# A change to a kernel

A Trainium2 kernel in raw Bass. Each change is traced through the code before it is run; then its result is given, and at the end why.

## The inputs

From the reference program:

~~~python
D_MODEL = 1024
BATCH = 1
SEQ = 512
DEPTH = 1
N_HEADS = 16
HEAD_DIM = 64
N_KV = 4
GROUP = N_HEADS // N_KV
ROPE_DIM = HEAD_DIM // 4
ROPE_THETA = 500000.0
CMP_BLOCK = 32
CMP_STRIDE = 16
CMP_HIDDEN = 4 * HEAD_DIM
SEL_BLOCK = 64
SEL_TOPK = 16
WINDOW = 512
Q_BLOCK = 128
CONV_DIM = D_MODEL
CONV_WIDTH = 31
D_FF = ((8 * D_MODEL // 3 + 255) // 256) * 256
EPS = 1e-6
SPLIT_SIZES = [N_HEADS * HEAD_DIM] + [N_KV * HEAD_DIM] * 6 + [3 * N_HEADS, CONV_DIM, CONV_DIM, D_MODEL, D_MODEL]
IN_COLS = sum(SPLIT_SIZES)
_first_inputs = first_inputs
_narrow_inputs = first_inputs
POOL_WINDOWS = (2, 4, 8, 16)
N_POOL_GROUPS = 4
POOL_WIDTH = D_MODEL // 2
POOL_GROUP = POOL_WIDTH // N_POOL_GROUPS
POOL_OUT_GROUP = D_MODEL // N_POOL_GROUPS
DN_HEADS = 8
DN_HEAD_DIM = 128
DN_WIDTH = DN_HEADS * DN_HEAD_DIM
CONV_K = 4
CHUNK = 64
D_FF_2 = 4 * D_MODEL
PLE_DIM = 256
LN_EPS = 1e-5
RMS_EPS = 1e-6
L2_EPS = 1e-6
DEEPNORM_ALPHA = (2.0 * DEPTH) ** 0.25
QKV_WIDTH = 3 * DN_WIDTH
def setup_inputs(seed=0):
    out = dict(first_inputs(seed))
    for name, value in second_inputs(seed + 1).items():
        if name != "x":
            out[name + "_2"] = value
    for name, value in third_inputs(seed + 2).items():
        if name != "x":
            out[name + "_3"] = value
    return out
def setup_inputs(seed=0):
    import zlib
    import numpy as np
    out = dict(_drawn_inputs(seed))
    spreads = {}
    factors = {'g_mix_3': 2.69, 'g_pe_3': 19.821, 'sinks_3': 4.763, 'rel_bias_3': 4.497}
    for name, (base, spread) in spreads.items():
        noise = np.random.default_rng([zlib.crc32(name.encode()), seed]).standard_normal(out[name].shape)
        drawn = base * np.exp(spread * noise) if base else spread * noise
        out[name] = __import__('jax').numpy.asarray(drawn.astype(out[name].dtype))
    for name, factor in factors.items():
        out[name] = (out[name] * factor).astype(out[name].dtype)
    return out
~~~

## The kernel

This version passes the check below. Parts that the changes do not touch are left out, as marked.

~~~python
import math
from contextlib import ExitStack
import numpy as np
import concourse.bass as bass
from concourse import mybir
F32 = mybir.dt.float32
F32R = mybir.dt.float32r
I32 = mybir.dt.int32
ALU = mybir.AluOpType
ACT = mybir.ActivationFunctionType
AX = mybir.AxisListType
P = 128
S = 512
D = 1024
KT = D // P
TT = S // P
NH, DH, NKV = 16, 64, 4
GROUP = NH // NKV
TAPS = 31
ROPED = [12, 13, 10, 11, 8, 9, 0, 1, 2, 3, 4, 5, 6, 7]
SWAPS = ((2, 3, 4), (5, 6, 7), (8, 9), (10, 11), (12, 13))
NCMP = 31
# ... lines 23 to 35 left out
    first, count, n = {}, {}, 0
# ... lines 37 to 41 left out
def places(*named):
    at, n = {}, 0
    for name, k in named:
        at[name] = n
        n += k
    return at, n
COLS = {
# ... lines 49 to 54 left out
CONSTS = {
# ... lines 56 to 64 left out
def constants():
    c = np.zeros((3, P, N_CONSTS), np.float32)
    def put(block, name, a):
        a = np.asarray(a, np.float32).reshape(P, -1)
        at = CONSTS[block][0][name]
# ... lines 70 to 85 left out
    first = (m % 2 == 1) & (k == m - 1)
# ... lines 87 to 99 left out
def build(nc, t, out, blocks=(1, 2, 3)):
    ctx = ExitStack()
    FIRST, COUNT, LAST, n_units = plan(blocks)
    with ctx:
        def sb(name, shape, dt=F32):
            return ctx.enter_context(nc.sbuf_tensor(name, shape, dt))
        def sem(name):
            return ctx.enter_context(nc.semaphore(name))
        psum = ctx.enter_context(nc.psum_tensor("bank", [P, 8 * 512], F32))
        bank = [psum[:, 512 * i:512 * i + 512] for i in range(8)]
# ... lines 110 to 112 left out
        X = sb("X", [P, KT, S])
        with nc.sbuf_tensor("act_f", [P, 4 * KT * S], F32) as act_f:
# ... lines 115 to 122 stand in the diff
        cst = sb("cst", [P, N_CONSTS])
# ... lines 124 to 130 stand in the diff
            return cols[:, bass.ds(COLS[block][0][name] + i, n)]
        def const(block, name, n=1, i=0):
# ... lines 133 to 145 stand in the diff
            at[0] += n
            assert at[0] <= BIG, at[0]
            return big[:, a:a + n]
# ... lines 149 to 165 stand in the diff
        CW2V = region(2 * DH).rearrange("p (c d) -> p c d", c=2)
        CST = region(4)
        CMP_FACTOR = region(8).rearrange("p (b q) -> p b q", b=2)
        MX = region(16).rearrange("p (b k) -> p b k", b=2)
        SUMS = region(8).rearrange("p (b k) -> p b k", b=4)
        FACTOR = region(2)
        HID = stat.rearrange("p a t -> p (a t)")[:, 0:4 * 124].rearrange("p (m c n) -> p m c n", m=2, c=2)
        at[0] = 0
        PAD = 3
        QKV = region(24 * (S + PAD)).rearrange("p (c t) -> p c t", t=S + PAD)
# ... lines 176 to 181 left out
        U_POOL = region(4 * (S + 16)).rearrange("p (c t) -> p c t", t=S + 16)
        WIN = region(2 * (S + 16)).rearrange("p (c t) -> p c t", t=S + 16)
        BA = region(TT * 16).rearrange("p (q c) -> p q c", q=TT)
        at[0] = after_heads
# ... lines 186 to 190 left out
        UM, ATT, KG = ([tile4(), tile4()] for _ in range(3))
        VNEW, RHS, ST = region(P), region(P), region(P)
        XM, EG = stat[:, 0].rearrange("p (q n) -> p q n", q=TT), stat[:, 1]
        VB = tmp[:, 2:4].rearrange("p b (q n) -> p b q n", q=TT)
        spare = act_f[:, 2 * KT * S:].rearrange("p (b c t) -> p b c t", b=2, t=S)[:, :, 4:8]
# ... lines 196 to 202 stand in the diff
        BIAS = region(8 * 256).rearrange("p (h n) -> p h n", h=8)
        LS = region(8 * S).rearrange("p (b a t) -> p b a t", b=2, a=TT)
        BIAS_T = LS[:, 1].rearrange("p a t -> p (a t)").rearrange("p (h n) -> p h n", h=8)
        SC = region(2 * S).rearrange("p (b n k) -> p b n k", b=2, n=2)
        P3 = SC.rearrange("p b n k -> p b (n k)")
        PTB = region(S).rearrange("p (n k) -> p n k", n=2)
        SW = region(16).rearrange("p (x b n) -> p x b n", x=4, b=2)
# ... lines 210 to 220 left out
        params_in, consts_in = sem("params_in"), sem("consts_in")
        x_in = sem("x_in")
        w_loaded = [sem("w_loaded_even"), sem("w_loaded_odd")]
        w_hi_ready, w_lo_ready = sem("w_hi_ready"), sem("w_lo_ready")
        mm_done = sem("mm_done")
        act_read, dve_read = sem("act_read"), sem("dve_read")
        sq_ready, sq_summed, mean_ready = sem("sq_ready"), sem("sq_summed"), sem("mean_ready")
        sq_added, x_summed = sem("sq_added"), sem("x_summed")
        var_ready, rstd_ready, centered = sem("var_ready"), sem("rstd_ready"), sem("centered")
        full_made, hi_made, lo_made = sem("full_made"), sem("hi_made"), sem("lo_made")
# ... lines 231 to 243 stand in the diff
        sw_qk, sw_kept, sw_neg, sw_exp, sw_scaled, sw_tr, sw_pt, sw_pv, masks_made_3, later_added, pads_zero_3, gates_open = (
            sem(n) for n in ("sw_qk", "sw_kept", "sw_neg", "sw_exp", "sw_scaled", "sw_tr", "sw_pt", "sw_pv", "masks_made_3",
                             "later_added", "pads_zero_3", "gates_open"))
        rel_in, rel_fill, bias_sum, bias_kept, bias_out, bias_in, kb_in, bias_turned, bias_placed = (
            sem(n) for n in ("rel_in", "rel_fill", "bias_sum", "bias_kept", "bias_out", "bias_in", "kb_in",
                             "bias_turned", "bias_placed"))
        pooled_mm, z_gate, gated_2, relu_made, p_in, x_added = (
            sem(n) for n in ("pooled_mm", "z_gate", "gated_2", "relu_made", "p_in", "x_added"))
        rope_sin, o_read, normed = sem("rope_sin"), sem("o_read"), sem("normed")
        masks_made = sem("masks_made")
        gate_scaled, proj_done, proj_kept = sem("gate_scaled"), sem("proj_done"), sem("proj_kept")
        tok_tr, tok_kept = sem("tok_tr"), sem("tok_kept")
        chunk_ready = sem("chunk_ready")
        window_step, pooled, conv4_tap, conv4_done, silu_done, pool_scaled = (
            sem(n) for n in ("window_step", "pooled", "conv4_tap", "conv4_done", "silu_done", "pool_scaled"))
        l2_sq, l2_sum, lr_done = (sem(n) for n in ("l2_sq", "l2_sum", "lr_done"))
        beta_made, sp_in, sp_log, dec_ready, gc_sum, gc_kept, rows_made, rows_tr, rows_kept, decays, rows_out = (
            sem(n) for n in ("beta_made", "sp_in", "sp_log", "dec_ready", "gc_sum", "gc_kept", "rows_made", "rows_tr", "rows_kept",
                             "decays", "rows_out"))
        rows_in = [sem("rows_in_even"), sem("rows_in_odd")]
# ... lines 264 to 279 left out
        def _(sp):
# ... lines 281 to 288 left out
        def _(pool):
# ... lines 290 to 299 left out
            def decay_arguments(h):
                rows = RB[:, h % 2].rearrange("p x (q n) -> p x q n", q=TT)
# ... lines 302 to 318 left out
            else:
                heads, end = FIRST["pool_w"], FIRST["pool_w"] + 18
# ... lines 321 to 346 left out
        def _(a):
            c = Count()
            def link(ins):
                ins.then_inc(act_step, 1)
                a.wait_ge(act_step, c.add("step"))
# ... lines 352 to 361 left out
            def split_hi(U, u):
                a.wait_ge(w_loaded[u], (U - u) * 8 + 16)
                a.wait_ge(mm_done, U - 1)
                a.copy(w_hi[:, u].rearrange("p k n -> p (k n)"), raw[:, u]).then_inc(w_hi_ready, 1)
# ... lines 366 to 495 left out
            def block_1():
# ... lines 497 to 504 left out
                a.activation(COS, COS, ACT.Sin, bias=const(1, "half_pi"), scale=-1.0).then_inc(rope_table, 1)
                gated("conv_gate", ACT.Sigmoid)
                def keep_qk(i, u, U, s):
                    a.wait_ge(mm_done, U + 1)
                    a.copy(QK[:, bass.ds(2 * i + u, 1), :].rearrange("p a t -> p (a t)"), bank[s][:]).then_inc(act_read, 1)
                loop("qk", keep_qk)
                c.add("read", 16)
                def pairs_of_positions():
                    a.wait_ge(roped, 2)
                    for m in range(2):
                        for g in range(NKV):
# ... lines 516 to 527 stand in the diff
                tables(SILU)
                for k in range(8):
                    U = FIRST["compress"] + k
                    split_hi(U + 1, (U + 1) % 2)
                    if k % 2:
# ... lines 533 to 547 stand in the diff
                a.wait_ge(blocks_made, 4)
                def keep_gate(p, at):
                    a.wait_ge(mm_done, FA + p + 1)
# ... lines 551 to 556 stand in the diff
                    tables(SILU)
                    for k in range(first, end):
                        a.wait_ge(centered, base + KT + k + 1)
                        if k >= 2:
                            a.wait_ge(lo_made, KT + k - 1)
                        a.activation(tmp[:, k % 2], Z_OUT[:, k], ACT.Silu, bias=col(1, "conv_nb", k),
                                     scale=col(1, "conv_ng", k)).then_inc(full_made, 1)
                def exps(n):
                    b, kw = n % 2, (n % 4 + 1) * P
                    a.wait_ge(neg_ready, n + 1)
                    if n >= 2:
                        a.wait_ge(tr_done, n - 1)
# ... lines 569 to 575 stand in the diff
                    a.wait_ge(tr_done, n + 1)
                    if n >= 2:
                        a.wait_ge(pv_done, n - 1)
                    kw = (qt + 1) * P
                    for j in range(2):
                        a.copy(PT[:, n % 2, j, 0:kw], bank[6 * j][:, 0:kw]).then_inc(pt_act, 1)
                    if qt == 0:
                        a.copy(PCT[:, h % 2, 0:3 * P], bank[0][:, P:4 * P])
                        a.copy(PCT[:, h % 2, 3 * P:4 * P], bank[6][:, P:2 * P]).then_inc(c_kept, 1)
                def compressed_exp(h):
                    a.wait_ge(c_shifted, h + 1)
                    a.activation(PC[:, :, 0:NCMP], PC[:, :, 0:NCMP], ACT.Exp, scale=0.125).then_inc(c_exp, 1)
                compressed_exp(0)
                for n in range(NH * TT + 1):
# ... lines 590 to 593 left out
                    if n % 8 == 2 and n // 8 < 6:
                        split_hi(FA + 3 + n // 8, (FA + 3 + n // 8) % 2)
# ... lines 596 to 598 left out
                        keep_pt(n - 1)
                a.wait_ge(lo_made, KT)
# ... lines 601 to 617 stand in the diff
                    if k == 7:
                        silus(4, 8, base)
                c.add("centered", 2 * KT)
                c.add("read", 8)
                def residual_back(i, u, U, s):
                    if u == 1:
                        a.wait_ge(merged, 2 * i + 1)
                        a.dma_start(X[:, bass.ds(2 * i, 1), :], t["x"][:, bass.ds(2 * i, 1), :]).then_inc(x_back, 16)
                loop("conv_out", residual_back)
                a.wait_ge(merged, 8)
                a.dma_start(X[:, 1:KT:2], t["x"][:, 1:KT:2]).then_inc(x_back, 16)
# ... lines 629 to 647 left out
            def block_2():
# ... lines 649 to 677 left out
                for k in range(24):
# ... lines 679 to 684 left out
                    if k == 22:
                        tables(LOG_EXP)
                        a.wait_ge(l2_sum, 16)
                        a.activation(HT[:, 5:7].rearrange("p x q h -> p (x q h)"), bank[5][:, 0:64], ACT.Ln,
                                     bias=const(2, "eps")).then_inc(lr_done, 1)
# ... lines 690 to 708 left out
                def decay(h):
                    a.wait_ge(rb_masked, h + 1)
                    to = RB[:, h % 2, 0:2].rearrange("p x t -> p (x t)")
# ... lines 712 to 833 left out
            def block_3():
# ... lines 835 to 847 left out
                for k in range(12):
# ... lines 849 to 851 left out
                    if 4 <= k < 8:
                        for h in range(2):
                            rows = slice(h * DH, h * DH + DH)
# ... lines 855 to 864 left out
                for g in range(2):
                    rows = slice(g * DH, g * DH + DH)
# ... lines 867 to 899 left out
                def window_pt(w):
# ... lines 901 to 903 left out
                    lo = P if w % 2 == 0 else 0
# ... lines 905 to 955 left out
        def _(v):
            c = Count()
            def link(ins):
                ins.then_inc(dve_step, 1)
                v.wait_ge(dve_step, c.add("step"))
# ... lines 961 to 1061 left out
            def scaled_operands(name, dst):
                first, n = FIRST[name], COUNT[name] // 2
                reads, used, made = c["act_read"], c["dve_read"], c["made"]
                with v.Fori(0, n) as i:
                    v.wait_ge(mm_done, first + 2 * i + 1)
                    v.tensor_tensor(tmp[:, 2], bank[first % 2][:], stat[:, 1], ALU.mult).then_inc(gate_scaled, 1)
                    v.wait_ge(mm_done, first + 2 * i + 2)
                    v.wait_ge(lo_made, made + i)
                    v.tensor_tensor(tmp[:, 3], bank[(first + 1) % 2][:], stat[:, 1], ALU.mult).then_inc(dve_read, 1)
# ... lines 1071 to 1074 left out
                    hi = HI[dst][:, bass.ds(i, 1), :].rearrange("p a t -> p (a t)")
                    lo = LO[dst][:, bass.ds(i, 1), :].rearrange("p a t -> p (a t)")
                    v.tensor_copy(hi, tmp[:, 3]).then_inc(hi_made, 1)
                    v.wait_ge(hi_made, made + i + 1)
                    v.tensor_tensor(lo, tmp[:, 3], hi.bitcast(F32), ALU.subtract).then_inc(lo_made, 1)
                c.add("act_read", n)
                c.add("dve_read", n)
                c.add("full", n)
# ... lines 1083 to 1089 stand in the diff
                link(v.tensor_copy(ang, tmp[:, 3].bitcast(I32)))
                link(v.tensor_scalar(ang, ang, const(1, "freq"), None, ALU.mult))
                link(v.tensor_scalar(turns, ang, 1.0 / (2 * np.pi), None, ALU.mult))
# ... lines 1093 to 1105 left out
                def conv_taps(first, end, acc_of):
                    for n in range(first, end):
                        i, j, b = n // (2 * TAPS), n % (2 * TAPS) // 2, n % 2
                        k = 2 * i + b
                        src, acc, w = Z[:, k, j:j + S], acc_of(b), col(1, "conv_w", TAPS * k + j)
                        if j:
                            v.wait_ge(conv_tap, 2 * (TAPS - 1) * i + 2 * j + b - 1)
                        else:
                            v.wait_ge(dve_read, k + 1)
                            if i:
                                v.wait_ge(conv_done, 2 * i + b - 1)
                        if j == 0:
                            v.tensor_scalar(acc, src, w, col(1, "conv_b", k), ALU.mult, ALU.add).then_inc(conv_tap, 1)
                        elif j < TAPS - 1:
# ... lines 1120 to 1126 stand in the diff
                    if i == 1:
                        v.wait_ge(pad_cleared, 1)
                    if 1 <= i < KT - 1:
                        conv_taps(PER_GATE * (i - 1), PER_GATE * i, in_psum)
                c.add("dve_read", 8)
                conv_taps(PER_GATE * (KT - 2), EARLY, in_psum)
                v.wait_ge(rope_table, 3)
                link(v.tensor_scalar(SIN, SIN, const(1, "rope_s"), None, ALU.mult))
                def blocks_with_positions(m):
                    full = tmp[:, 2:4].rearrange("p a t -> p (a t)")[:, 0:8 * 124]
                    v.wait_ge(pair_keys_in, 16 * 16)
                    for half in range(2):
# ... lines 1139 to 1145 left out
                        hi = HI[B].rearrange("p c t -> p (c t)")[:, at_c:at_c + 8 * 124]
                        lo = LO[B].rearrange("p c t -> p (c t)")[:, at_c:at_c + 8 * 124]
                        link(v.tensor_copy(hi, full))
                        v.tensor_tensor(lo, full, hi.bitcast(F32), ALU.subtract).then_inc(blocks_made, 1)
                        v.wait_ge(blocks_made, 2 * m + half + 1)
                for k, chunk in enumerate(ROPED):
                    v.wait_ge(swapped, k + 1)
                    v.tensor_tensor(tmp[:, k % 2], bank[2 + k % 2][:], SIN, ALU.mult).then_inc(rope_sin, 1)
                    link(v.tensor_tensor(QK[:, chunk], QK[:, chunk], COS, ALU.mult))
                    v.wait_ge(rope_sin, k + 1)
                    v.tensor_tensor(QK[:, chunk], QK[:, chunk], tmp[:, k % 2], ALU.add).then_inc(roped, 1)
                    if k == 7:
# ... lines 1158 to 1178 stand in the diff
                    o = bank[7][:, (n % 2) * 256:(n % 2) * 256 + 3 * DH].rearrange("p (x d) -> p x d", x=3)
                    to = O_TOK[:, h // 2 % 2, qt, (h % 2) * DH:(h % 2) * DH + DH]
                    v.wait_ge(exp_done, 2 * n + 2)
                    link(v.reciprocal(FACTOR, SUMS[:, n % 4, :]))
                    link(v.tensor_tensor(FACTOR, FACTOR, V_TOK[:, 4, qt, NH + h:h + 2 * NH + 1:NH], ALU.mult))
                    v.wait_ge(pv_done, n + 1)
                    link(v.tensor_scalar(to, o[:, 0], FACTOR[:, 0:1], None, ALU.mult))
                    link(v.scalar_tensor_tensor(to, o[:, 1], FACTOR[:, 1:2], to, ALU.mult, ALU.add))
                    v.scalar_tensor_tensor(to, o[:, 2], CMP_FACTOR[:, h % 2, qt:qt + 1], to, ALU.mult, ALU.add).then_inc(combined, 1)
                def per_row(x):
# ... lines 1189 to 1195 stand in the diff
                    v.tensor_tensor(PC[:, :, 0:NCMP], sc, per_row(CST), ALU.subtract).then_inc(c_shifted, 1)
                def compressed_sum(h):
                    to = CMP_FACTOR[:, h % 2]
                    v.wait_ge(c_exp, h + 1)
                    link(v.tensor_reduce(to, PC[:, :, 0:NCMP], AX.X, ALU.add))
                    link(v.reciprocal(to, to))
                    link(v.tensor_tensor(to, to, V_TOK[:, 4, :, h:h + 1].rearrange("p q a -> p (q a)"), ALU.mult))
                def keep_heads(hp):
                    v.wait_ge(o_turned, hp + 1)
                    v.tensor_copy(TURNED[:, hp], bank[3]).then_inc(o_read, 1)
                N = NH * TT
                v.wait_ge(pads_zero, 3)
                compressed_shift(0)
                for n in range(N + 3):
# ... lines 1210 to 1214 left out
                        compressed_sum(0)
                    if n % 4 == 2 and n // 4 + 1 < NH:
# ... lines 1217 to 1224 stand in the diff
                v.wait_ge(o_read, 8)
                v.wait_ge(conv_done, KT)
# ... lines 1227 to 1230 left out
                for k in range(KT):
                    v.tensor_tensor(Z_OUT[:, k], Z_OUT[:, k], stat[:, 1], ALU.mult).then_inc(centered, 1)
                split(KT, lambda k, to: None, B)
                v.wait_ge(act_read, reads + 8)
                v.wait_ge(attn_gate_open, 8)
                first, made, used = FIRST["conv_out"], c["made"], c["dve_read"]
                with v.Fori(0, 4) as i:
                    for u in range(2):
                        n = 2 * i + u
                        z = Z[:, bass.ds(n, 1), TAPS - 1:].rearrange("p a t -> p (a t)")
                        hi = HI[A][:, bass.ds(n, 1), :].rearrange("p a t -> p (a t)")
                        lo = LO[A][:, bass.ds(n, 1), :].rearrange("p a t -> p (a t)")
                        g = GA[:, bass.ds(n, 1), :].rearrange("p a t -> p (a t)")
                        v.tensor_tensor(g, g, TURNED[:, bass.ds(n, 1), :].rearrange("p a t -> p (a t)"), ALU.mult).then_inc(attn_gated, 1)
# ... lines 1245 to 1285 left out
            def squared_relu(name, dst, scaled=False):
# ... lines 1287 to 1289 left out
                with v.Fori(0, 4) as i:
                    for u in range(2):
# ... lines 1292 to 1306 left out
                        hi = HI[dst][:, bass.ds(n, 1), :].rearrange("p a t -> p (a t)")
                        lo = LO[dst][:, bass.ds(n, 1), :].rearrange("p a t -> p (a t)")
# ... lines 1309 to 1315 left out
            def block_2():
# ... lines 1317 to 1326 left out
                for g in range(4):
                    v.wait_ge(act_read, reads + g + 1)
                    src = U_POOL[:, g]
                    w = 1
                    for r in range(g + 1):
                        dst = WIN[:, r % 2]
                        link(v.tensor_tensor(dst[:, 16:], src[:, 16:], src[:, 16 - w:16 - w + S], ALU.add))
                        src, w = dst, 2 * w
# ... lines 1335 to 1357 left out
                def conv4(i):
                    v.wait_ge(act_read, reads + 5 + 2 * i + 2)
                    for j in range(4):
                        for b in range(2):
                            k = 2 * i + b
                            src = QKV[:, k, j:j + S]
# ... lines 1364 to 1489 left out
                with v.Fori(0, 4) as i:
                    for u in range(2):
# ... lines 1492 to 1494 left out
                        hi = HI[B][:, bass.ds(n, 1), :].rearrange("p a t -> p (a t)")
                        lo = LO[B][:, bass.ds(n, 1), :].rearrange("p a t -> p (a t)")
# ... lines 1497 to 1657 left out
        def _(pe):
# ... lines 1659 to 1666 left out
            def mean():
                pe.wait_ge(x_summed, c.add("x_summed", KT - 1))
                pe.matmul(bank[6][:], ones, stat[:, 0], start=True, stop=True).then_inc(mean_ready, 1)
# ... lines 1670 to 1754 left out
            def block_1():
# ... lines 1756 to 1769 left out
                for k in range(8):
# ... lines 1771 to 1774 left out
                    for kt in range(KT):
                        at_c = 2048 * m + (8 * half + kt) * 124
                        hi = HI[B].rearrange("p c t -> p (c t)")[:, at_c:at_c + 124]
                        lo = LO[B].rearrange("p c t -> p (c t)")[:, at_c:at_c + 124]
# ... lines 1779 to 1786 left out
                for g in range(NKV):
                    for mt in range(2):
                        ins = pe.matmul(bank[7][0:NCMP, g * DH:(g + 1) * DH], HID[:, 1, mt, g * NCMP:(g + 1) * NCMP], CW2V[:, mt],
                                        start=mt == 0, stop=mt == 1)
                ins.then_inc(cmp_sum, 1)
                FA = FIRST["attn_gate"]
                banks_free()
                for p in range(2):
                    unit(FA + p, (FA + p) % 2, A)
# ... lines 1796 to 1824 stand in the diff
                    if k == 0:
                        pe.wait_ge(w_lo_ready, U + 1)
# ... lines 1827 to 1830 left out
                def transposes(n):
                    h, qt, b = n // 4, n % 4, n % 2
# ... lines 1833 to 1835 left out
                    if qt == 0:
                        pe.wait_ge(c_exp, h + 1)
                        for q in range(TT):
                            to = bank[0][:, P + q * P:2 * P + q * P] if q < 3 else bank[6][:, P:2 * P]
# ... lines 1840 to 1846 left out
                def values(n):
                    h, qt, b = n // 4, n % 4, n % 2
# ... lines 1849 to 1851 left out
                    if n:
                        pe.wait_ge(combined, n)
                    o = bank[7][:, b * 256:b * 256 + 3 * DH].rearrange("p (x d) -> p x d", x=3)
                    for j in range(2):
                        for k in range(qt + 1):
                            pe.matmul(o[:, j], PT[:, b, j, k * P:k * P + P],
                                      V_TOK[:, 2 * j + g // 2, k, (g % 2) * DH:(g % 2) * DH + DH], start=k == 0, stop=k == qt)
                    pe.matmul(o[:, 2], PCT[:, h % 2, qt * P:qt * P + P], VC_T[:, g * DH:(g + 1) * DH],
                              start=True, stop=True).then_inc(pv_done, 1)
                def turn_heads(hp):
                    pe.wait_ge(combined, 8 * hp + 8)
                    for q in range(TT):
                        ins = pe.transpose(bank[3][:, q * P:q * P + P], O_TOK[:, hp % 2, q], ident)
# ... lines 1865 to 1873 stand in the diff
                    if n < N:
                        scores(n)
# ... lines 1876 to 1883 left out
                    if n >= 2:
                        values(n - 2)
# ... lines 1886 to 1898 stand in the diff
                single("attn_out", dve_read, A, fresh=True)
                for q in range(3):
# ... lines 1901 to 1952 left out
            def block_2():
# ... lines 1954 to 1958 left out
                def length_squares(k):
                    pe.wait_ge(l2_sq, k + 1)
                    for q in range(TT):
                        at = k // 8 * 32 + q * 8 + k % 8
# ... lines 1963 to 2134 left out
            def block_3():
# ... lines 2136 to 2161 left out
                def suffix(m):
# ... lines 2163 to 2165 left out
                    ins = pe.matmul(o[:, 0:w], const(3, "minus_sum", 128), LS[:, h % 2, st, 0:w], start=False, stop=st == 3,
                                    skip_group_check=True)
# ... lines 2168 to 2173 left out
                def values(m):
# ... lines 2175 to 2178 left out
                    pe.matmul(bank[5][:, st * P:], VP[:, h, st], tmp[:, m % 4, 0:S - P * st], start=m % 8 == 0, stop=m % 8 == 7,
                              skip_group_check=True).then_inc(pv3_done, 1)
# ... lines 2181 to 2282 left out
    q, kc, vc, ks, vs, kw, vw, ng, ua, ub, ga, gc = [units(w[:, a:b]) for a, b in zip(edges[:-1], edges[1:])]
# ... lines 2284 to 2314 left out
        at = COLS[block][0][name] + i
# ... lines 2316 to 2368 left out
~~~

## The check

Each version is built for the chip and then run in the instruction-level simulator with its race detector on. The run must end, and the outputs must be finite and agree with the reference within bounds. A version can fail by a data race, a semaphore race, a deadlock, NaN or inf, wrong values, a read of memory that it has not written, or a refusal by the build. The simulator fills memory that was never written with NaN and refuses most reads of bytes that still belong to an earlier tile.

## Change 1, to the kernel above

~~~diff
--- before.py
+++ after.py
@@ -115,8 +115,9 @@
             pass
         act = sb("act", [P, 2, 2, KT, S], F32R)
         BIG = 21616
-        MASKS = 2 * P + TT * NCMP
-        with nc.sbuf_tensor("mask_r", [P, MASKS + 4 * S], F32R) as mask_r:
+        NC2 = NCMP + 1
+        MASKS = 3 * P + TT * NC2 + 2 * NKV * NC2
+        with nc.sbuf_tensor("big_r", [P, BIG], F32R) as big_r:
             pass
         big = sb("big", [P, BIG])
         cols = sb("cols", [P, N_COLS])
@@ -124,7 +125,7 @@
         tmp = sb("tmp", [P, 4, S])
         stat = sb("stat", [P, 2, S])
         HI, LO = (act[:, 0, 0], act[:, 1, 0]), (act[:, 0, 1], act[:, 1, 1])
-        EMB = mask_r[:, MASKS:].rearrange("p (x c t) -> p x c t", x=2, t=S)
+        EMB = big_r[:, 2 * P:2 * P + 4 * S].rearrange("p (x c t) -> p x c t", x=2, t=S)
         HI, LO = HI + (EMB[:, 0],), LO + (EMB[:, 1],)
         A, B, E = 0, 1, 2
         def col(block, name, i=0, n=1):
@@ -133,13 +134,19 @@
             at = CONSTS[block][0][name] + i
             return cst[:, at:at + n]
         ident, ones = const(1, "ident", 128), const(1, "ones", 128)
-        IDENT_R, CAUSAL_R, CMP_MASK_R = mask_r[:, 0:P], mask_r[:, P:2 * P], mask_r[:, 2 * P:MASKS]
-        def keys_padded(branch, parity, g):
-            return act[:, 1, branch, 4 * parity + g].bitcast(F32)
+        IDENT_R, CAUSAL_R, CAUSAL_2R = big_r[:, 0:P], big_r[:, P:2 * P], big_r[:, P:3 * P]
+        CMP_MASK_R = big_r[:, 3 * P:3 * P + TT * NC2]
+        KC_R = big_r[:, 3 * P + TT * NC2:MASKS].rearrange("p (x g n) -> p x g n", x=2, g=NKV)
+        KEYS = act[:, 1].rearrange("p x c t -> p (x c t)").rearrange("p (g x n) -> p g x n", g=NKV, x=2)
+        def key_half(g, x, branch, half):
+            return KEYS[half * DH:half * DH + DH, g, x].rearrange("p (k j c) -> p k j c", j=2, c=P)[:, :, branch]
         def score_tile(n):
             kw = (n % 4 + 1) * P
-            step = kw if kw <= 256 else 512
-            return psum[:, 1024 + 1024 * (n % 2):][:, 0:2 * step].rearrange("p (j k) -> p j k", j=2)[:, :, 0:kw]
+            return psum[:, 1024 + 1024 * (n % 2):][:, 0:2 * kw]
+        def score_branches(n):
+            return score_tile(n).rearrange("p (k j c) -> p j k c", j=2, c=P)
+        def by_tile(x):
+            return x.rearrange("p (k c) -> p k c", c=P)
         at = [MASKS]
         def region(n):
             a = at[0]
@@ -149,17 +156,23 @@
         ZW = S + TAPS - 1
         Z = region(KT * ZW).rearrange("p (c t) -> p c t", t=ZW)
         Z_OUT = Z[:, :, TAPS - 1:]
+        QUERIES = big_r[:, at[0]:at[0] + 16 * S].rearrange("p (h t) -> p h t", t=S)
         QK = region(16 * S).rearrange("p (c t) -> p c t", t=S)
         V_TOK = region(5 * TT * P).rearrange("p (u t f) -> p u t f", u=5, t=TT)
         GA = X
-        TURNED = QK[:, 8:16]
+        TURNED = QK[:, 0:8]
+        Q_RAW, K_RAW = X[:, 3], X[:, 4:8]
+        def query_parts(h):
+            p, o = (h % 2) * DH, (1 - h % 2) * DH
+            return QUERIES[p:p + DH, h], QUERIES[o:o + DH, h], (Q_RAW if h < 2 else QK[:, h // 2])[p:p + DH]
+        def key_raw(g, branch):
+            return by_tile(K_RAW[(g % 2) * DH:(g % 2) * DH + DH, 2 * branch + g // 2])
         SCR = region(4 * S)
         COS, SIN = SCR[:, 0:S], SCR[:, S:2 * S]
-        CONV_GATE = QK[:, 0:8]
+        CONV_GATE = QK[:, 8:16]
         PT = SCR.rearrange("p (b a t) -> p b a t", b=2, a=2)
         PC = region(TT * P).rearrange("p (q n) -> p q n", q=TT)
         PCT = region(2 * S).rearrange("p (b n) -> p b n", b=2)
-        KC_PADDED = region(2 * NKV * NCMP).rearrange("p (b n) -> p b n", b=2)
         VC_T = region(NKV * DH)
         O_TOK = region(2 * S).rearrange("p (b q n) -> p b q n", b=2, q=TT)
         CW2K = region(2 * P).rearrange("p (c d) -> p c d", c=2)
@@ -196,7 +209,7 @@
         RB, QG = spare[:, :, 0:3], spare[:, :, 3]
         ROWS = RB[:, 1]
         head_rows = nc.dram_tensor("head_rows", (8, 3, S), F32, kind="Internal").ap() if 2 in blocks else None
-        at[0] = MASKS
+        at[0] = 2 * P
         QA, QB = (region(4 * S).rearrange("p (c t) -> p c t", t=S) for _ in range(2))
         VP = region(8 * TT * P).rearrange("p (h t f) -> p h t f", h=8, t=TT)
         VW = region(4 * TT * P).rearrange("p (x t f) -> p x t f", x=4, t=TT)
@@ -231,13 +244,15 @@
         dve_step, act_step = sem("dve_step"), sem("act_step")
         pad_cleared, conv_tap, conv_done = sem("pad_cleared"), sem("conv_tap"), sem("conv_done")
         rope_table, swapped, roped = sem("rope_table"), sem("swapped"), sem("roped")
-        pair_keys_in, keys_in, x_back, out_stored = sem("pair_keys_in"), sem("keys_in"), sem("x_back"), sem("out_stored")
+        pair_keys_in, x_back, out_stored = sem("pair_keys_in"), sem("x_back"), sem("out_stored")
         blocks_made, hidden_sum, hidden_ready, cmp_sum, cmp_ready = (
             sem("blocks_made"), sem("hidden_sum"), sem("hidden_ready"), sem("cmp_sum"), sem("cmp_ready"))
         qk_done, neg_ready, exp_done, tr_done, pt_act, pv_done, merged = (
             sem(n) for n in ("qk_done", "neg_ready", "exp_done", "tr_done", "pt_act", "pv_done", "merged"))
-        pads_zero, keys_zero, combined, o_turned, attn_gate_open, attn_gated = (
-            sem(n) for n in ("pads_zero", "keys_zero", "combined", "o_turned", "attn_gate_open", "attn_gated"))
+        pads_zero, combined, o_turned, attn_gate_open, attn_gated = (
+            sem(n) for n in ("pads_zero", "combined", "o_turned", "attn_gate_open", "attn_gated"))
+        raw_kept, q_hi_made, q_lo_made, k_hi_made, k_lo_made, kc_hi_made = (
+            sem(n) for n in ("raw_kept", "q_hi_made", "q_lo_made", "k_hi_made", "k_lo_made", "kc_hi_made"))
         c_scores, c_shifted, c_exp, c_kept = (sem(n) for n in ("c_scores", "c_shifted", "c_exp", "c_kept"))
         z_ready, sp_ready, l_ready, suffixed, a_ready, pv3_done, y_kept = (
             sem(n) for n in ("z_ready", "sp_ready", "l_ready", "suffixed", "a_ready", "pv3_done", "y_kept"))
@@ -516,12 +531,18 @@
                             src = QK[(g % 2) * DH:(g % 2) * DH + DH, 12 + 2 * m + g // 2, :]
                             a.dma_start(X[0:DH, 4 * m + g, :], src).then_inc(pair_keys_in, 16)
                             a.dma_start(X[DH:P, 4 * m + g, 0:S - 1], src[:, 1:S]).then_inc(pair_keys_in, 16)
-                def keys_in_halves():
-                    for branch, chunk in ((0, 8), (1, 10)):
-                        for parity in range(2):
-                            for odd in range(2):
-                                to = act[parity * DH:parity * DH + DH, 1, branch, 4 * parity + odd:4 * parity + 4:2].bitcast(F32)
-                                a.dma_start(to, QK[odd * DH:odd * DH + DH, chunk:chunk + 2, :]).then_inc(keys_in, 16)
+                def query_high(c):
+                    a.wait_ge(raw_kept, 2)
+                    if c <= 3:
+                        a.wait_ge(q_lo_made, min(8 - 2 * c, 7))
+                    for h in (2 * c, 2 * c + 1):
+                        hi, _, raw_q = query_parts(h)
+                        ins = a.copy(hi, raw_q)
+                    ins.then_inc(q_hi_made, 1)
+                def keys_high(g):
+                    for j in range(2):
+                        for half in range(2):
+                            a.copy(key_half(g, 0, j, half), key_raw(g, j)).then_inc(k_hi_made, 1)
                 tables(SIGMOID)
                 token_major("token_major", 5, lambda k: [(V_TOK[:, k], slice(0, P))],
                             lambda k: ACT.Sigmoid if k == 4 else ACT.Copy, lambda k: pairs_of_positions() if k == 0 else None)
@@ -533,15 +554,11 @@
                         m, mt = k // 4, k // 2 % 2
                         a.wait_ge(mm_done, U + 1)
                         a.activation(HID[:, m, mt], bank[2 + k // 2][:, 0:124], ACT.Silu).then_inc(hidden_ready, 1)
-                a.wait_ge(mm_done, FIRST["attn_gate"])
-                keys_in_halves()
+                    query_high(7 - k)
                 tables(LOG_EXP)
                 a.wait_ge(pads_zero, 3)
                 a.wait_ge(cmp_sum, 1)
-                for half in range(2):
-                    rows = slice(half * DH, half * DH + DH)
-                    ins = a.copy(KC_PADDED[rows, half], bank[6][rows, 0:124])
-                ins.then_inc(cmp_ready, 1)
+                a.copy(KC_R[:, 0, :, 0:NCMP], bank[6][:, 0:124].rearrange("p (g n) -> p g n", g=NKV)).then_inc(kc_hi_made, 1)
                 a.wait_ge(cmp_sum, 2)
                 a.copy(VC_T[0:NCMP, :], bank[7][0:NCMP, 0:NKV * DH]).then_inc(cmp_ready, 1)
                 FA = FIRST["attn_gate"]
@@ -551,6 +568,8 @@
                     a.copy(GA[:, p], at).then_inc(act_read, 1)
                 for p in range(2):
                     split_hi(FA + p + 1, (FA + p + 1) % 2)
+                    keys_high(2 * p)
+                    keys_high(2 * p + 1)
                     keep_gate(p, bank[(FA + p) % 2])
                 c.add("read", 8)
                 def silus(first, end, base):
@@ -569,7 +588,7 @@
                     if n >= 4:
                         a.wait_ge(combined, n - 3)
                     for j in range(2):
-                        a.activation(tmp[:, 2 * b + j, 0:kw], score_tile(n)[:, j], ACT.Exp, bias=MX[:, b, 2 + j:3 + j],
+                        a.activation(by_tile(tmp[:, 2 * b + j, 0:kw]), score_branches(n)[:, j], ACT.Exp, bias=MX[:, b, 2 + j:3 + j],
                                      scale=0.125, accum_out=SUMS[:, n % 4, j:j + 1]).then_inc(exp_done, 1)
                 def keep_pt(n):
                     h, qt = n // 4, n % 4
@@ -601,17 +620,19 @@
                 base = c["centered"]
                 for k in range(8):
                     U = FIRST["conv_merge_gate"] + k
-                    split_hi(U + 1, (U + 1) % 2)
-                    if k < 4:
-                        for j in (2 * k, 2 * k + 1):
+                    if k != 5:
+                        split_hi(U + 1, (U + 1) % 2)
+                    a.wait_ge(mm_done, U + 1)
+                    a.activation(CONV_GATE[:, k], bank[U % 2][:], ACT.Sigmoid).then_inc(act_read, 1)
+                    if k < 2:
+                        for j in range(4 * k, 4 * k + 4):
+                            a.activation(GA[:, j], GA[:, j], ACT.Sigmoid).then_inc(attn_gate_open, 1)
+                    if 1 <= k <= 3:
+                        for j in ((0, 1), (2, 3, 4), (5, 6, 7))[k - 1]:
                             a.wait_ge(centered, base + j + 1)
                             square(tmp[:, j % 2], Z_OUT[:, j])
-                    a.wait_ge(mm_done, U + 1)
-                    a.activation(CONV_GATE[:, k], bank[U % 2][:], ACT.Sigmoid).then_inc(act_read, 1)
-                    if k < 4:
-                        for j in (2 * k, 2 * k + 1):
-                            a.activation(GA[:, j], GA[:, j], ACT.Sigmoid).then_inc(attn_gate_open, 1)
                     if k == 4:
+                        split_hi(U + 2, U % 2)
                         rstd()
                     if k == 5:
                         silus(0, 4, base)
@@ -1083,7 +1104,7 @@
                 c.add("made", n)
             def block_1():
                 v.memset(PC, 0.0).then_inc(pads_zero, 1)
-                v.memset(KC_PADDED, 0.0).then_inc(pads_zero, 1)
+                v.memset(big_r[:, 3 * P:MASKS].bitcast(F32), 0.0).then_inc(pads_zero, 1)
                 v.memset(VC_T, 0.0).then_inc(pads_zero, 1)
                 v.wait_ge(params_in, c.add("params", 16 * 5))
                 ang, turns = tmp[:, 2], SIN
@@ -1120,7 +1141,18 @@
                             v.scalar_tensor_tensor(acc, src, w, acc, ALU.mult, ALU.add).then_inc(conv_tap, 1)
                         else:
                             v.scalar_tensor_tensor(src, src, w, acc, ALU.mult, ALU.add).then_inc(conv_done, 1)
-                in_psum, in_sbuf = (lambda b: bank[4 + b][:]), (lambda b: stat[:, b])
+                in_psum = lambda b: bank[4 + b][:]
+                def last_taps(k, first, end, acc):
+                    for j in range(first, end):
+                        src, w = Z[:, k, j:j + S], col(1, "conv_w", TAPS * k + j)
+                        if j:
+                            v.wait_ge(conv_tap, (TAPS - 1) * k + j)
+                        if j == 0:
+                            v.tensor_scalar(acc, src, w, col(1, "conv_b", k), ALU.mult, ALU.add).then_inc(conv_tap, 1)
+                        elif j < TAPS - 1:
+                            v.scalar_tensor_tensor(acc, src, w, acc, ALU.mult, ALU.add).then_inc(conv_tap, 1)
+                        else:
+                            v.scalar_tensor_tensor(src, src, w, acc, ALU.mult, ALU.add).then_inc(conv_done, 1)
                 EARLY, PER_GATE = KT * TAPS * 3 // 4, 13
                 for i in range(KT):
                     conv_gate(i)
@@ -1158,21 +1190,38 @@
                         blocks_with_positions(0)
                     if k == 11:
                         blocks_with_positions(1)
+                v.tensor_copy(K_RAW, QK[:, 8:12]).then_inc(raw_kept, 1)
+                v.tensor_copy(Q_RAW, QK[:, 0]).then_inc(raw_kept, 1)
+                v.wait_ge(raw_kept, 2)
+                for i in range(8):
+                    v.wait_ge(q_hi_made, i + 1)
+                    for h in (14 - 2 * i, 15 - 2 * i):
+                        hi, lo, raw_q = query_parts(h)
+                        ins = v.tensor_tensor(lo, raw_q, hi.bitcast(F32), ALU.subtract)
+                    ins.then_inc(q_lo_made, 1)
+                last_taps(KT - 2, 0, TAPS, tmp[:, 0])
                 v.wait_ge(tok_kept, 5)
                 for q in range(TT):
                     link(v.tensor_scalar(V_TOK[:, 4, q, 0:NH], V_TOK[:, 4, q, 0:NH], const(1, "cmp_valid", 1, q), None, ALU.mult))
-                for dst, name, width in ((IDENT_R, "ident", P), (CAUSAL_R, "causal", P), (CMP_MASK_R, "cmp_mask", TT * NCMP)):
-                    v.tensor_copy(dst, const(1, name, width)).then_inc(masks_made, 1)
-                v.wait_ge(mm_done, FIRST["attn_gate"])
-                for parity in range(2):
-                    rows = slice((1 - parity) * DH, (1 - parity) * DH + DH)
-                    v.memset(act[rows, 1, :, 4 * parity:4 * parity + 4].bitcast(F32), 0.0).then_inc(keys_zero, 1)
+                for dst, name, width in ((IDENT_R, "ident", P), (CAUSAL_R, "causal", P), (CAUSAL_2R[:, P:], "causal", P),
+                                         (CMP_MASK_R.rearrange("p (q n) -> p q n", q=TT)[:, :, 0:NCMP], "cmp_mask", TT * NCMP)):
+                    src = const(1, name, width)
+                    v.tensor_copy(dst, src if width == P else src.rearrange("p (q n) -> p q n", q=TT)).then_inc(masks_made, 1)
+                v.wait_ge(kc_hi_made, 1)
+                v.tensor_tensor(KC_R[:, 1, :, 0:NCMP], bank[6][:, 0:124].rearrange("p (g n) -> p g n", g=NKV),
+                                KC_R[:, 0, :, 0:NCMP].bitcast(F32), ALU.subtract).then_inc(cmp_ready, 1)
+                for g in range(NKV):
+                    for j in range(2):
+                        for half in range(2):
+                            own = key_half(g, 0, j, g % 2).bitcast(F32)
+                            v.wait_ge(k_hi_made, 4 * g + 2 * j + 2)
+                            v.tensor_tensor(key_half(g, 1, j, half), key_raw(g, j), own, ALU.subtract).then_inc(k_lo_made, 1)
                 gates_before = c["act_read"] + 8 + 16 + 5
                 reads = gates_before + 8
                 def maxima(n):
                     b = n % 2
                     v.wait_ge(qk_done, n + 1)
-                    link(v.tensor_reduce(MX[:, b, 0:2], score_tile(n), AX.X, ALU.max))
+                    link(v.tensor_reduce(MX[:, b, 0:2], score_branches(n), AX.XY, ALU.max))
                     v.tensor_scalar(MX[:, b, 2:4], MX[:, b, 0:2], -0.125, None, ALU.mult).then_inc(neg_ready, 1)
                 def combine(n):
                     h, qt = n // 4, n % 4
@@ -1189,7 +1238,7 @@
                     return x.unsqueeze(2).to_broadcast([P, TT, NCMP])
                 def compressed_shift(h):
                     v.wait_ge(c_scores, h + 1)
-                    sc = bank[5][:, 0:TT * NCMP].rearrange("p (q n) -> p q n", q=TT)
+                    sc = bank[5][:, 0:TT * NC2].rearrange("p (q n) -> p q n", q=TT)[:, :, 0:NCMP]
                     link(v.tensor_reduce(CST, sc, AX.X, ALU.max))
                     if h:
                         v.wait_ge(tr_done, 4 * h - 3)
@@ -1217,8 +1266,8 @@
                         compressed_shift(n // 4 + 1)
                     if n % 4 == 3 and n // 4 + 1 < NH:
                         compressed_sum(n // 4 + 1)
-                    if n < KT * TAPS - EARLY:
-                        conv_taps(EARLY + n, EARLY + n + 1, in_sbuf)
+                    if n < TAPS:
+                        last_taps(KT - 1, n, n + 1, stat[:, 1])
                     if n >= 13 and (n - 13) % 8 == 0:
                         keep_heads((n - 13) // 8)
                 keep_heads(7)
@@ -1796,29 +1845,31 @@
                 pe.wait_ge(cmp_ready, 2)
                 def scores(n):
                     h, qt = n // 4, n % 4
-                    q = QK[:, h // 2, qt * P:qt * P + P]
-                    kw = (qt + 1) * P
+                    g, q = h // GROUP, QUERIES[:, h, qt * P:qt * P + P]
+                    n_cols = 2 * (qt + 1) * P
+                    if n % (4 * GROUP) == 0:
+                        pe.wait_ge(k_lo_made, 4 * g + 4)
                     if n >= 2:
                         pe.wait_ge(exp_done, 2 * n - 2)
                     if n % 8 == 6 and n >= 14:
                         pe.wait_ge(o_read, (n - 6) // 8)
                     if qt == 3 and h + 1 < NH:
                         pe.wait_ge(c_shifted, h + 2)
-                    for j in range(2):
-                        o = score_tile(n)[:, j]
-                        pe.matmul(o, q, keys_padded(j, h % 2, h // GROUP)[:, 0:kw], start=True, stop=False)
-                        ins = pe.matmul(o[:, kw - P:kw], IDENT_R, CAUSAL_R, start=False, stop=True)
-                    ins.then_inc(qk_done, 1)
+                    o = score_tile(n)
+                    for a in range(0, n_cols, S):
+                        e = min(a + S, n_cols)
+                        pe.matmul(o[:, a:e], q, KEYS[:, g, 0, a:e], start=True, stop=False)
+                        pe.matmul(o[:, a:e], q, KEYS[:, g, 1, a:e], start=False, stop=e < n_cols)
+                    pe.matmul(o[:, n_cols - 2 * P:], IDENT_R, CAUSAL_2R, start=False, stop=True).then_inc(qk_done, 1)
                 def compressed_scores(h):
                     g = h // GROUP
                     if h:
                         pe.wait_ge(c_shifted, h)
-                    pe.matmul(bank[5][:, 0:TT * NCMP], IDENT_R, CMP_MASK_R, start=True, stop=False,
-                              skip_group_check=True)
+                    pe.matmul(bank[5][:, 0:TT * NC2], IDENT_R, CMP_MASK_R, start=True, stop=False, skip_group_check=True)
                     for qt in range(TT):
-                        ins = pe.matmul(bank[5][:, qt * NCMP:(qt + 1) * NCMP], QK[:, h // 2, qt * P:qt * P + P],
-                                        KC_PADDED[:, h % 2, g * NCMP:(g + 1) * NCMP], start=False, stop=qt == TT - 1,
-                                        skip_group_check=True)
+                        for x in range(2):
+                            ins = pe.matmul(bank[5][:, qt * NC2:(qt + 1) * NC2], QUERIES[:, h, qt * P:qt * P + P], KC_R[:, x, g],
+                                            start=False, stop=qt == TT - 1 and x == 1, skip_group_check=True)
                     ins.then_inc(c_scores, 1)
                 def gate_filler(i):
                     U, k = FA + 2 + i // KT, i % KT
@@ -1865,9 +1916,8 @@
                     ins.then_inc(o_turned, 1)
                 pe.wait_ge(act_read, c["act_read"] + 2)
                 pe.wait_ge(tok_kept, 5)
-                pe.wait_ge(masks_made, 3)
-                pe.wait_ge(keys_zero, 2)
-                pe.wait_ge(keys_in, 16 * 8)
+                pe.wait_ge(masks_made, 4)
+                pe.wait_ge(q_lo_made, 8)
                 N = NH * TT
                 compressed_scores(0)
                 for n in range(N + 2):
@@ -1886,13 +1936,14 @@
                 turn_heads(7)
                 c.add("act_read", 8)
                 pe.wait_ge(o_read, 8)
-                mean()
                 for k in range(KT):
                     U = FIRST["conv_merge_gate"] + k
                     if k:
                         pe.wait_ge(act_read, c["act_read"] + k - 1)
                     unit(U, U % 2, A)
-                    if k == 3:
+                    if k == 1:
+                        mean()
+                    if k == 4:
                         sum_squares()
                 c.add("act_read", KT)
                 single("conv_out", dve_read, B, fresh=True)
~~~

### Trace

1. Hunks in order.
- Memory: `mask_r` becomes `big_r`, an F32R alias of `big`. MASKS grows and EMB moves to column 256. KEYS lies over `act[:, 1]`.
- Scores: `score_tile` is packed, with `score_branches` and `by_tile` added.
- Regions: QUERIES lies over QK, Q_RAW and K_RAW over X. TURNED and CONV_GATE swap halves, and KC_PADDED goes. Block 3 starts at 2P.
- Semaphores: `keys_in` and `keys_zero` go, and six appear.
- ACT: `query_high`, `keys_high`, KC_R high part, exp by branch, reordered conv_merge loop.
- DVE: memset of `big_r[3P:MASKS]`, `last_taps`, raw copies, low parts, four masks, AX.XY maxima.
- PE: new `scores` and `compressed_scores`, new waits, `mean()` after k=1, `sum_squares()` after k=4.

2. Does BIG still hold block 1? MASKS = 384+128+256 = 768. Z brings 5104, QK 13296, V_TOK 15856, SCR 17904, PC 18416, PCT 19440, VC_T 19696, O_TOK 20720, CW2K 20976, CW2V 21104, and the small ones 21142. That is below 21616. Block 3 starts 124 columns lower than before, keeps columns 0:256, and EMB again starts where QA starts.

3. Do in-place QUERIES writes destroy raw heads? Heads 2c and 2c+1 write chunks 2c and 2c+1 from raw chunk c.
- c=7 writes 14 and 15. Their old readers are the pair DMAs, and DVE passed `v.wait_ge(pair_keys_in, 16 * 16)` before `raw_kept`.
- c=5 and c=4 write 8 to 11, which `v.tensor_copy(K_RAW, QK[:, 8:12])` saved.
- c=3 writes 6 and 7, raw for c=6 and c=7. The low parts of those are i=1 and i=0, and the wait is 8-6=2.
- c=2 waits 4 (c=5, 4 finished) and writes 4 and 5. c=1 waits 6 and writes 2 and 3.
- c=0 waits 7, so raw chunk 1 is consumed, and raw 0 is in Q_RAW.
Every threshold is exactly the number needed.

4. Does that exchange deadlock? ACT at compress k=0 waits `raw_kept` 2, which DVE raises after all 14 ropes. These need `swapped` from PE. SWAPS has five groups, as token_major has five units, but the PE lines that place the swaps are left out. Even inside a compress trip, `split_hi(U + 1...)` precedes `query_high`. DVE then waits `q_hi_made` i+1 while ACT waits only for lower-numbered low parts. No printed cycle exists.

5. Is X free for the raw copies? `blocks_with_positions(1)` ran at k=11 on DVE and waited on `blocks_made`, so X was read before K_RAW is written. Later GA writes: chunks 0 and 1 miss the raw data. Chunks 2 to 7 are kept inside the attention loop, where ACT has passed `neg_ready`. DVE raises that after its whole low-key loop. ScalarE and VectorE queues are strict FIFO, as the Trainium skill's PSUM page states, and the low-key loop has semaphore waits between its instructions. `query_high`, with one increment on the second copy, leans on the same engine order.

6. KEYS overwrites operand B. Are the compress matmuls finished? `keys_high` follows `a.wait_ge(cmp_sum, 2)`, and PE raises that after the hidden sums. DVE waits `k_hi_made` 4g+2j+2: for g=0 j=0 that is 2, both halves; for g=3 j=1 it is 16. PE waits `k_lo_made` 4g+4 at n=0, 16, 32, 48, the group changes.

7. Are the new DVE operands legal? The Trainium skill's VectorE page warns of two SBUF inputs starting in different quadrants. For queries, `hi` and `raw_q` both start at p, and only the output is at o. For keys, `own` uses `g % 2`, the start of `key_raw`. KC low reads one PSUM and one SBUF tensor, both from partition 0.

8. Is the product right? Query rows hold high in one half and low in the other, and both key halves hold the same key part. Two matmuls give (qh+ql)·kh + (qh+ql)·kl. Columns are (k j c), so the last 256 are tile qt of both branches, which CAUSAL_2R masks.
- n=0: 256 columns, one piece.
- n=2: 0:512 stops, 512:768 stays open until the mask.
- n=3: 0:512, 512:1024, mask on 768:1024.
Each output stays in one bank, and the second piece has its own start.

9. Can packing hit another bank user? Even n uses banks 2 and 3, odd n 4 and 5; qt=1 uses only bank 4, and qt=3 reaches bank 5 after `c_shifted` h+2. Bank 3 is reached only at qt=2, guarded by `o_read` at n=14. Exp j=0 now also reads bank 5 at qt=3, yet PE waits `exp_done` by pairs, and j=1 follows j=0. The left-out lines placing `compressed_scores` cannot be checked.

10. Does the compressed part read unwritten bytes? Column 31 of every 32 is zeroed by the memset of 3P:MASKS. ACT waits `pads_zero` 3 before writing KC_R. DVE reads bank 6 only after `kc_hi_made`, so no ACT/DVE collision arises. `cmp_ready` gets one from DVE and one from VC_T: 2. The mask copy fills 31 of 32, and the shift reads `0:NCMP`. `masks_made` reaches 4.

11. Conv counts: EARLY = 186 taps finish channels 0 to 5, so `conv_tap` = 180. Channel 6 waits 180+j, channel 7 210+j, and `conv_done` ends at 8. The accumulator tmp[:, 0] is done before `neg_ready` lets exp write it. HID fills 496 of the 512 columns of stat[:, 0], so stat[:, 1] is clear. Channel 6 at j=0 has lost its `dve_read` wait, but linked DVE instructions after the gates lie between.

12. Do TURNED writes hit live queries? `keep_heads(hp)` overwrites chunk hp after head 2hp+1 is combined, and hp ≤ 2hp+1; at hp=7, head 7 is long done. CONV_GATE in 8:16 is written after a conv_merge unit, past all scores.

13. Tail loop: PE runs units 0 and 1, then `mean()`. ACT at k=1 has already split unit 2 and evacuated unit 1 before it waits `centered`. Squares are 2+3+3 = 8 by k=3, with unit 4 split at the start of k=3, so PE reaches `sum_squares`. At k=4 `split_hi(U + 2, U % 2)` waits `mm_done` U+1, already passed, before `rstd()`; k=5 skips that split. No weight is missed or split twice.

14. Forecast: no fault closes from printed lines. The riskiest access is the in-place overwrite of raw queries, closed by `a.wait_ge(q_lo_made, min(8 - 2 * c, 7))`. Remaining risk lies in the left-out PE order and in same-engine ordering around K_RAW. A pass is expected.

Verdict before the run: it passes the check (chance of passing: 82 in 100).

### Result

The version passed the check. It also gave the right result on a Trainium2 chip.

## Why change 1 passed

A near version read memory that it had not written, or went out of bounds:

~~~text
RuntimeError: Attempt to read data for sbuf tensor big_r (id: 12) accessed memory that's potentially conflicting with
  - big (line 105, 
~~~

From that version to this one:

~~~diff
--- before.py
+++ after.py
@@ -1105,5 +1105,5 @@
             def block_1():
                 v.memset(PC, 0.0).then_inc(pads_zero, 1)
-                v.memset(big[:, 3 * P:MASKS], 0.0).then_inc(pads_zero, 1)
+                v.memset(big_r[:, 3 * P:MASKS].bitcast(F32), 0.0).then_inc(pads_zero, 1)
                 v.memset(VC_T, 0.0).then_inc(pads_zero, 1)
                 v.wait_ge(params_in, c.add("params", 16 * 5))
~~~

`big_r` and `big` are two names for the same bytes. The easiest place to break was the padding that NC2 = 32 adds: column 31 of each group. Neither copy writes it. The mask copy fills `[:, :, 0:NCMP]`, and the KC_R writes fill `0:NCMP`. PE nevertheless reads all 128 columns of `CMP_MASK_R` and all 32 of `KC_R[:, x, g]`. That leaves 4 + 8 = 12 columns whose only earlier writer is the memset.

`v.memset(big_r[:, 3 * P:MASKS].bitcast(F32), 0.0)` writes columns 384 to 767 under the name that PE reads. The near version zeroed the same bytes through `big`, and its message rejects a read of `big_r` as "potentially conflicting with" `big`. The message does not name the instruction. The reader is likely a compressed-score matmul, the mask one first.

The rule comes from the message: most reads must find bytes last written under their own tensor name. As both memsets address the same bytes, the refusal looks like the checker's alone; the near version on a chip was not run. The other `big_r` reads of block 1 have writers under `big_r`: the query high and low parts fill both halves of each head, and the copies fill identity and causal.

The trace in hindsight. Step 10 decided it, but only in part: it says column 31 "is zeroed by the memset of 3P:MASKS" and never asks under which name, the one point on which the near version fell. Step 14 ranked the query overwrite first instead; that ordering does hold. Recounted: the last region ends at 21142, the query waits are 2, 4, 6 and 7, `conv_tap` is 180 after 186 taps, and the squares are 2+3+3 = 8. Steps 4, 5, 9 and 12 lean on left-out lines: where PE places the swaps, where ACT keeps gates 2 to 7, and where the compressed scores and head turns fall. The pass settles those for the simulator, and the chip run gave right results.

To carry over. When operands move into a retyped alias of a buffer and gain padding columns, list the columns that the copies skip but a matmul reads. Check that whatever fills them writes through the same tensor name as the reader.
